# A change to a kernel

A Trainium2 kernel in Tile for eight cores. Each change is traced through the code before it is run; then its result is given, and at the end why.

## The inputs

From the reference program:

~~~python
D_MODEL = 1024
BATCH = 1
SEQ = 1024
DEPTH = 1
RET_HEADS = 4
RET_HEAD_DIM = 128
RET_WIDTH = RET_HEADS * RET_HEAD_DIM
RET_CHUNK = 128
SWA_Q_HEADS = 8
SWA_KV_HEADS = 2
SWA_HEAD_DIM = 64
SWA_WIDTH = SWA_Q_HEADS * SWA_HEAD_DIM
SWA_KV_WIDTH = SWA_KV_HEADS * SWA_HEAD_DIM
WINDOW = 128
MIX_WIDTH = RET_WIDTH + SWA_WIDTH
IN_COLS = 4 * RET_WIDTH + SWA_WIDTH + 2 * SWA_KV_WIDTH
ROPE_THETA = 10000.0
PEER_HEADS = 8
PEER_N_KEYS = 128
PEER_N_EXPERTS = PEER_N_KEYS * PEER_N_KEYS
PEER_QUERY_DIM = 256
PEER_HALF = PEER_QUERY_DIM // 2
PEER_TOPK = 16
PEER_TOKEN_BLOCK = 128
LN_EPS = 1e-5
GN_EPS = 1e-6
ALPHA = (2.0 * DEPTH) ** 0.25
BETA = (8.0 * DEPTH) ** -0.25
NEG_INF = -1e30
kernel_name = "hymba_retnet_swa_peer_deepnorm"
_drawn_inputs = setup_float32
def setup_float32(seed: int = 0) -> dict:
    key = jax.random.key(0)
    ks = jax.random.split(key, 13)
    f32 = jnp.float32
    col_scale = jnp.concatenate([
        jnp.ones((2 * RET_WIDTH,), f32),
        jnp.full((RET_WIDTH,), BETA, f32),
        jnp.ones((RET_WIDTH,), f32),
        jnp.ones((SWA_WIDTH + SWA_KV_WIDTH,), f32),
        jnp.full((SWA_KV_WIDTH,), BETA, f32),
    ])
    x = jax.random.normal(ks[0], (BATCH, SEQ, D_MODEL), f32)
    w_in = jax.random.normal(ks[1], (DEPTH, D_MODEL, IN_COLS), f32) * (D_MODEL ** -0.5) * col_scale
    ret_gn_w = 1.0 + 0.02 * jax.random.normal(ks[2], (DEPTH, RET_WIDTH), f32)
    swa_sinks = 0.5 * jax.random.normal(ks[3], (DEPTH, SWA_Q_HEADS), f32)
    w_out = jax.random.normal(ks[4], (DEPTH, MIX_WIDTH, D_MODEL), f32) * (MIX_WIDTH ** -0.5) * BETA
    ln1_w = 1.0 + 0.02 * jax.random.normal(ks[5], (DEPTH, D_MODEL), f32)
    ln1_b = 0.02 * jax.random.normal(ks[6], (DEPTH, D_MODEL), f32)
    w_pq = jax.random.normal(ks[7], (DEPTH, D_MODEL, PEER_HEADS * PEER_QUERY_DIM), f32) * (D_MODEL ** -0.5)
    peer_sub_keys = jax.random.normal(ks[8], (DEPTH, PEER_HEADS, 2, PEER_N_KEYS, PEER_HALF), f32) * (PEER_HALF ** -0.5)
    peer_u = jax.random.normal(ks[9], (DEPTH, PEER_N_EXPERTS, D_MODEL), f32) * (D_MODEL ** -0.5) * BETA
    peer_v = jax.random.normal(ks[10], (DEPTH, PEER_N_EXPERTS, D_MODEL), f32) * BETA
    ln2_w = 1.0 + 0.02 * jax.random.normal(ks[11], (DEPTH, D_MODEL), f32)
    ln2_b = 0.02 * jax.random.normal(ks[12], (DEPTH, D_MODEL), f32)
    return {"x": x, "w_in": w_in, "ret_gn_w": ret_gn_w, "swa_sinks": swa_sinks, "w_out": w_out,
            "ln1_w": ln1_w, "ln1_b": ln1_b, "w_pq": w_pq, "peer_sub_keys": peer_sub_keys,
            "peer_u": peer_u, "peer_v": peer_v, "ln2_w": ln2_w, "ln2_b": ln2_b}
def setup_float32(seed=0):
    import zlib
    import numpy as np
    out = dict(_drawn_inputs(seed))
    spreads = {}
    factors = {'ret_gn_w': 5.7, 'swa_sinks': 8.0, 'ln2_w': 2.829, 'ln2_b': 2.887}
    for name, (base, spread) in spreads.items():
        noise = np.random.default_rng([zlib.crc32(name.encode()), seed]).standard_normal(out[name].shape)
        drawn = base * np.exp(spread * noise) if base else spread * noise
        out[name] = __import__('jax').numpy.asarray(drawn.astype(out[name].dtype))
    for name, factor in factors.items():
        out[name] = (out[name] * factor).astype(out[name].dtype)
    return out
def setup_inputs():
    return {k: jnp.asarray(v).astype(jnp.bfloat16) for k, v in setup_float32(0).items()}
~~~

## The kernel

This version passes the check below.

~~~python
import numpy as np
import ml_dtypes
import concourse.bass as bass
import concourse.tile as tile
from concourse import mybir
from concourse.kernels.custom_comms.mesh import (
    tile_mesh_allgather_device,
    tile_mesh_alltoall_device,
    tile_mesh_reducescatter_device,
)
F32 = mybir.dt.float32
BF = mybir.dt.bfloat16
U32 = mybir.dt.uint32
ALU = mybir.AluOpType
ACT = mybir.ActivationFunctionType
AX = mybir.AxisListType
GROUPS = [list(range(8))]
P = 128
ALPHA = 2.0 ** 0.25
LN_EPS = 1e-5
GN_EPS = 1e-6
CORES = ("core_a", "core_b", "hbm")
PAIR_ROWS = [16 // (a + 1) for a in range(16)]
PAIR_START = [sum(PAIR_ROWS[:a]) for a in range(16)]
NPAIR = sum(PAIR_ROWS)
NS = 32
ND = P - NS
def input_shard_spec():
    return {
        "peer_v": (None, CORES, None),
    }
def _tables():
    log_g = np.log(1.0 - 2.0 ** (-5.0 - np.arange(4, dtype=np.float64)))
    t = np.arange(P, dtype=np.float64)
    def rope(pos, d):
        inv = 1.0 / (10000.0 ** (np.arange(0, d, 2, dtype=np.float64) / d))
        ang = pos[:, None] * inv[None, :]
        c, s = np.cos(ang), np.sin(ang)
        return np.concatenate([c, c], 1), np.concatenate([-s, s], 1)
    tabs, masks = [], []
    for c in range(8):
        pos = c * P + t
        cr, sr = rope(pos, 128)
        cs, ss = rope(pos, 64)
        cp, sp = rope(pos - P, 64)
        sc = 64 ** -0.5
        vs = np.exp(-(t[:, None] + 1) * log_g[None, :]) * 128 ** -0.5
        send = np.broadcast_to(np.exp(-c * P * log_g)[None, :], (P, 4))
        recv = np.broadcast_to(np.exp(c * P * log_g)[None, :], (P, 4))
        mj = np.broadcast_to((np.arange(8) < c).astype(np.float64)[None, :], (P, 8))
        eps = GN_EPS * np.exp(-2 * (t[:, None] + 1) * log_g[None, :])
        tabs.append(np.concatenate([cr, sr, cs, ss, cs * sc, ss * sc, cp, sp, vs, send, recv, mj, eps], 1))
        rel = (t[:, None] + P) - np.arange(2 * P)[None, :]
        ok = (rel >= 0) & (rel < P)
        if c == 0:
            ok = ok & (np.arange(2 * P)[None, :] >= P)
        masks.append(np.where(ok, 0.0, -1e30))
    f32 = np.stack(tabs).astype(np.float32)
    mask = np.stack(masks).astype(ml_dtypes.bfloat16)
    iota = np.broadcast_to(np.arange(P)[None, :], (P, P))
    start = np.broadcast_to(np.array(PAIR_START)[None, :], (P, 16))
    dstart = np.broadcast_to(np.diff(np.array(PAIR_START), prepend=0)[None, :], (P, 16))
    iota2 = np.repeat(iota, 2, axis=1)
    sel = np.zeros((P, P))
    sel[np.arange(P) % 8, np.arange(P)] = 1.0
    cst = np.concatenate([np.eye(P), np.triu(np.ones((P, P))), iota2, start, dstart, sel], 1).astype(ml_dtypes.bfloat16)
    avg = (np.arange(P)[:, None] // 8 == np.arange(P)[None, :] // 8) / 8.0
    return f32, mask, cst, avg.astype(np.float32)
def bc(ap, axis, n):
    shape = list(ap.shape)
    shape.insert(axis, n)
    return ap.unsqueeze(axis).to_broadcast(shape)
def kernel(tc, ins, outs):
    nc = tc.nc
    x, w_in, w_out, w_pq = ins["x"][0], ins["w_in"][0], ins["w_out"][0], ins["w_pq"][0]
    keys, pu, pv = ins["peer_sub_keys"][0], ins["peer_u"][0], ins["peer_v"][0]
    out = outs[0][0]
    f32_np, mask_np, cst_np, avg_np = _tables()
    NT = f32_np.shape[2]
    t_f32 = nc.inline_tensor(f32_np, "t_f32")
    t_mask = nc.inline_tensor(mask_np, "t_mask")
    t_cst = nc.inline_tensor(cst_np, "t_cst")
    t_avg = nc.inline_tensor(avg_np, "t_avg")
    V, S, G, T = nc.vector, nc.scalar, nc.gpsimd, nc.tensor
    import contextlib
    with contextlib.ExitStack() as es:
        cp = es.enter_context(tc.sbuf_pool(name="cp", bufs=1))
        big = es.enter_context(tc.sbuf_pool(name="big", bufs=1))
        es1 = es.enter_context(contextlib.ExitStack())
        wk = es1.enter_context(tc.sbuf_pool(name="p1", bufs=1))
        p1 = wk
        ps = es.enter_context(tc.psum_pool(name="ps", bufs=1))
        def psum(tag, shape, dt=F32, bufs=2):
            return ps.tile(shape, dt, name=tag, tag=tag, bufs=bufs)
        pid = nc.sync.partition_id()
        prev = nc.sync.snap(nc.s_max(pid - 1, 0)) if hasattr(nc, "s_max") else None
        early = big.tile([P, 8192], BF, name="early", tag="hA")
        wgrp = {}
        for nm, lo, hi in (("rk", 512, 1024), ("rv", 1024, 1536), ("sq", 2048, 2560), ("rq", 0, 512), ("rg", 1536, 2048),
                           ("skv", 2560, 2816)):
            wgrp[nm] = (p1.tile([P, 8, hi - lo], BF, name="w_" + nm, tag="w_" + nm), lo, hi)
        wv = w_in.rearrange("(k p) c -> p k c", p=P)
        def load_win(nm):
            t, lo, hi = wgrp[nm]
            for k in range(0, 8, 4 if nm == "skv" else 2):
                kk = k + (4 if nm == "skv" else 2)
                nc.sync.dma_start(out=t[:, k:kk, :], in_=wv[:, k:kk, lo:hi])
        xo = p1.tile([P, 1024], BF, name="xo")
        nc.sync.dma_start(out=xo[:], in_=x[bass.ds(pid * P, P), :])
        cst = cp.tile([P, cst_np.shape[1]], BF, name="cst")
        nc.sync.dma_start(out=cst[:], in_=t_cst[:, :])
        ident, triu, iota2 = cst[:, 0:128], cst[:, 128:256], cst[:, 256:512].rearrange("p (i u) -> p i u", u=2)
        startT, dstartT, sel = cst[:, 512:528], cst[:, 528:544], cst[0:8, 544:672]
        iota16 = iota2[:, 0:16, 0]
        load_win("rk")
        tab = p1.tile([P, NT], F32, name="tab")
        nc.sync.dma_start(out=tab[:], in_=t_f32[bass.ds(pid, 1), :, :].rearrange("o p n -> p (o n)"))
        o = 0
        def tk(n):
            nonlocal o
            o += n
            return tab[:, o - n:o]
        cr, sr, cs, ss, csq, ssq, cpv, spv = tk(128), tk(128), tk(64), tk(64), tk(64), tk(64), tk(64), tk(64)
        vs, send, recv, mj, epsr = tk(4), tk(4), tk(4), tk(8), tk(4)
        load_win("rv")
        xp = p1.tile([P, 1024], BF, name="xp", tag="xp")
        nc.sync.dma_start(out=xp[:], in_=x[bass.ds(((pid + 7) % 8) * P, P), :])
        load_win("skv")
        maskb = p1.tile([P, 256], BF, name="maskb")
        nc.sync.dma_start(out=maskb[:], in_=t_mask[bass.ds(pid, 1), :, :].rearrange("o p n -> p (o n)"))
        sink = cp.tile([P, 8], BF, name="sink")
        nc.sync.dma_start(out=sink[:], in_=ins["swa_sinks"][0:1, :].to_broadcast([P, 8]))
        load_win("sq")
        load_win("rq")
        gnw = p1.tile([P, 512], BF, name="gnw")
        nc.sync.dma_start(out=gnw[:], in_=ins["ret_gn_w"][0:1, :].to_broadcast([P, 512]))
        load_win("rg")
        wout = p1.tile([P, 8, 1024], BF, name="wout")
        wov = w_out.rearrange("(k p) c -> p k c", p=P)
        for k in (4, 5, 6, 7, 0, 1, 2, 3):
            nc.sync.dma_start(out=wout[:, k, :], in_=wov[:, k, :])
        lnc = cp.tile([8, 4, 128], BF, name="lnc")
        for i, nm in enumerate(("ln1_w", "ln1_b", "ln2_w", "ln2_b")):
            nc.sync.dma_start(out=lnc[:, i, :], in_=ins[nm][0].rearrange("(k p) -> k p", p=P))
        UT = big.tile([P, 16, 8, 128], BF, name="UT", tag="UT")
        ust = []
        for i, nm in enumerate(("rk", "rv", "sq", "rq")):
            ust.append(p1.tile([P, 4, 1024], BF, name=f"ust{i}", tag="w_" + nm))
            for j in range(4):
                nc.sync.dma_start(out=ust[i][:, j, :], in_=pu[bass.ds(pid * 2048 + (4 * i + j) * P, P), :])
        keyn = p1.tile([P, 16, 128], BF, name="keyn", tag="w_skv")
        nc.sync.dma_start(out=keyn[:], in_=keys.rearrange("h q k d -> (h q k) d").rearrange("(p r) d -> p r d", p=P))
        avg = cp.tile([P, P], F32, name="avg")
        nc.sync.dma_start(out=avg[:], in_=t_avg[:, :])
        wpq = big.tile([P, 8, 2048], BF, name="wpq", tag="R3")
        wpv = w_pq.rearrange("(k p) c -> p k c", p=P)
        wpd = []
        for i in range(4):
            for k in range(0, 8, 2):
                wpd.append(nc.sync.dma_start(out=wpq[:, k:k + 2, 512 * i:512 * (i + 1)],
                                             in_=wpv[:, k:k + 2, 512 * i:512 * (i + 1)]))
        halfn = cp.tile([P, 16], F32, name="halfn")
        G.memset(halfn[:], -0.5)
        es_m = es1.enter_context(contextlib.ExitStack())
        ET = mybir.EngineType
        es_m.enter_context(tc.manual_schedule(engines={ET.PE, ET.DVE, ET.Activation}))
        def transpose8(dst, src_ap, eng, n=8):
            tp = psum("tp", [P, n, 128], BF)
            for k in range(n):
                T.transpose(tp[:, k, :], src_ap[:, k * 128:(k + 1) * 128], ident)
            if eng is S:
                S.copy(dst, tp[:])
            else:
                V.tensor_copy(dst, tp[:])
        def ut(i, eng):
            transpose8(UT[:, i, :, :], ust[i // 4][:, i % 4, :], eng)
        xT = p1.tile([P, 8, 128], BF, name="xT")
        transpose8(xT[:], xo[:], V)
        mI = p1.tile([P, 7, 128], BF, name="mI")
        for j in range(7):
            V.tensor_scalar(mI[:, j, :], ident, mj[:, j:j + 1], None, op0=ALU.mult)
        def proj(nm, src):
            t, lo, hi = wgrp[nm]
            pj = psum("pj", [P, 512], F32, bufs=3)
            for k in range(8):
                T.matmul(pj[:, 0:hi - lo], src[:, k, :], t[:, k, :], start=(k == 0), stop=(k == 7))
            return pj
        def rope(dst, src, H, D, ct, st, add=None):
            s4 = src.rearrange("p (h d) -> p h d", h=H)
            hd = D // 2
            t1 = wk.tile([P, H, D], F32, name="rp1", tag="rp1", bufs=2)
            t2 = wk.tile([P, H, D], F32, name="rp2", tag="rp2", bufs=2)
            V.tensor_tensor(t1[:], s4, bc(ct, 1, H), op=ALU.mult)
            V.tensor_tensor(t2[:, :, 0:hd], s4[:, :, hd:D], bc(st[:, 0:hd], 1, H), op=ALU.mult)
            V.tensor_tensor(t2[:, :, hd:D], s4[:, :, 0:hd], bc(st[:, hd:D], 1, H), op=ALU.mult)
            (add or G).tensor_tensor(dst.rearrange("p (h d) -> p h d", h=H), t1[:], t2[:], op=ALU.add)
        rk = p1.tile([P, 512], BF, name="rk")
        pj = proj("rk", xT)
        rope(rk[:], pj[:], 4, 128, cr, sr)
        vn = p1.tile([P, 4, 128], BF, name="vn")
        pj = proj("rv", xT)
        V.tensor_tensor(vn[:], pj[:].rearrange("p (h d) -> p h d", h=4), bc(vs, 2, 128), op=ALU.mult)
        kvp = psum("mm", [P, 512], bufs=3)
        for h in range(4):
            T.matmul(kvp[:, h * 128:(h + 1) * 128], rk[:, h * 128:(h + 1) * 128], vn[:, h, :], start=True, stop=True)
        kvm = p1.tile([P, 512], BF, name="kvm")
        V.tensor_tensor(kvm[:].rearrange("p (h d) -> p h d", h=4), kvp[:].rearrange("p (h d) -> p h d", h=4),
                        bc(send, 2, 128), op=ALU.mult)
        kva = early[:, 0:4096].rearrange("p (a b) -> p a b", a=8)
        tile_mesh_allgather_device(tc, kva, kvm[:], "R p f -> S p R f", replica_groups=GROUPS)
        qkT = p1.tile([P, 8, 128], BF, name="qkT")
        tp = psum("tp", [P, 8, 128], BF)
        for h in range(4):
            T.transpose(tp[:, h, :], rk[:, h * 128:(h + 1) * 128], ident)
        S.copy(qkT[:, 4:8, :], tp[:, 0:4, :])
        xpT = p1.tile([P, 8, 128], BF, name="xpT")
        transpose8(xpT[:], xp[:], S)
        sk = p1.tile([P, 2, 128], BF, name="sk")
        sv = p1.tile([P, 2, 128], BF, name="sv")
        for i, (src, ct, st) in enumerate(((xpT, cpv, spv), (xT, cs, ss))):
            pj = proj("skv", src)
            rope(sk[:, i, :], pj[:, 0:128], 2, 64, ct, st)
            S.copy(sv[:, i, :], pj[:, 128:256])
        sq = p1.tile([P, 512], BF, name="sq")
        pj = proj("sq", xT)
        rope(sq[:], pj[:], 8, 64, csq, ssq, V)
        skT = p1.tile([64, 2, 256], BF, name="skT")
        tp = psum("tp", [64, 8, 128], BF)
        for kvh in range(2):
            for i in range(2):
                T.transpose(tp[:, 2 * kvh + i, :], sk[:, i, kvh * 64:(kvh + 1) * 64], ident)
        S.copy(skT[:].rearrange("p k (i t) -> p (k i) t", i=2), tp[:, 0:4, :])
        mx = cp.tile([P, 8], F32, name="mx")
        nmx = cp.tile([P, 8], F32, name="nmx")
        sm = cp.tile([P, 8], F32, name="sm")
        pT = early[:, 6144:8192].rearrange("p (a b c) -> p a b c", a=8, b=2)
        pbs = {}
        def scores(hh):
            sp = psum("mm", [P, 2, 256], bufs=3)
            for j in range(2):
                h = 2 * hh + j
                T.matmul(sp[:, j, :], sqT[:, h, :], skT[:, h // 4, :], start=True, stop=False)
                T.matmul(sp[:, j, :], ident, maskb[:], start=False, stop=True)
            c = slice(2 * hh, 2 * hh + 2)
            V.tensor_reduce(mx[:, c], sp[:], axis=AX.X, op=ALU.max)
            V.tensor_tensor(mx[:, c], mx[:, c], sink[:, c], op=ALU.max)
            V.tensor_scalar(nmx[:, c], mx[:, c], -1.0, None, op0=ALU.mult)
            pb = wk.tile([P, 2, 256], BF, name="pb", tag="pb", bufs=4)
            for j in range(2):
                h = 2 * hh + j
                S.activation(pb[:, j, :], sp[:, j, :], ACT.Exp, bias=nmx[:, h:h + 1], accum_out=sm[:, h:h + 1])
            pbs[hh] = pb
        def ptrans(hh):
            tp = psum("tp", [P, 8, 128], BF)
            for j in range(2):
                for i in range(2):
                    T.transpose(tp[:, 2 * j + i, :], pbs[hh][:, j, i * 128:(i + 1) * 128], ident)
            V.tensor_copy(pT[:, 2 * hh:2 * hh + 2, :, :].rearrange("p a b t -> p (a b) t"), tp[:, 0:4, :])
        rq = p1.tile([P, 512], BF, name="rq")
        pj = proj("rq", xT)
        sqT = p1.tile([64, 8, 128], BF, name="sqT")
        tp = psum("tp", [64, 8, 128], BF)
        for h in range(8):
            T.transpose(tp[:, h, :], sq[:, h * 64:(h + 1) * 64], ident)
        V.tensor_copy(sqT[:], tp[:])
        rope(rq[:], pj[:], 4, 128, cr, sr, V)
        for hh in range(3):
            scores(hh)
        stp = psum("pj", [P, 512], bufs=3)
        for j in range(7):
            T.matmul(stp[:], mI[:, j, :], kva[:, j, :], start=(j == 0), stop=(j == 6))
        pjg = proj("rg", xT)
        tp = psum("tp", [P, 8, 128], BF)
        for h in range(4):
            T.transpose(tp[:, h, :], rq[:, h * 128:(h + 1) * 128], ident)
        V.tensor_copy(qkT[:, 0:4, :], tp[:, 0:4, :])
        st = p1.tile([P, 4, 128], BF, name="st")
        V.tensor_tensor(st[:], stp[:].rearrange("p (h d) -> p h d", h=4), bc(recv, 2, 128), op=ALU.mult)
        scores(3)
        scp = psum("mm", [P, 4, 128], bufs=3)
        for h in range(4):
            T.matmul(scp[:, h, :], qkT[:, 4 + h, :], qkT[:, h, :], start=True, stop=True)
        scT = p1.tile([P, 4, 128], BF, name="scT")
        V.tensor_tensor(scT[:], scp[:], bc(triu, 1, 4), op=ALU.mult)
        sg = p1.tile([P, 512], F32, name="sg")
        th = wk.tile([P, 512], F32, name="th", tag="rp1", bufs=2)
        ptrans(0)
        ptrans(1)
        es8 = cp.tile([P, 8], F32, name="es8")
        V.tensor_tensor(es8[:], sink[:], mx[:], op=ALU.subtract)
        S.activation(es8[:], es8[:], ACT.Exp)
        yp = psum("mm", [P, 4, 128], bufs=3)
        for h in range(4):
            T.matmul(yp[:, h, :], scT[:, h, :], vn[:, h, :], start=True, stop=False)
            T.matmul(yp[:, h, :], qkT[:, h, :], st[:, h, :], start=False, stop=True)
        S.activation(th[:], pjg[:], ACT.Tanh, scale=0.5)
        gs = cp.tile([P, 4, 6], F32, name="gs")
        ga = cp.tile([P, 4, 2], F32, name="ga")
        grs = cp.tile([P, 4], F32, name="grs")
        for h in range(4):
            V.bn_stats(gs[:, h, :], yp[:, h, :])
        V.tensor_scalar(th[:], th[:], 1.0, 0.5, op0=ALU.add, op1=ALU.mult)
        for h in range(4):
            V.bn_aggr(ga[:, h, :], gs[:, h, :])
        V.tensor_tensor(grs[:], ga[:, :, 1], epsr, op=ALU.add)
        G.tensor_tensor(grs[:], grs[:], halfn[:, 0:4], op=ALU.pow)
        V.tensor_tensor(sg[:], th[:], pjg[:], op=ALU.mult)
        G.tensor_tensor(sg[:], sg[:], gnw[:], op=ALU.mult)
        ptrans(2)
        ptrans(3)
        V.tensor_tensor(sm[:], sm[:], es8[:], op=ALU.add)
        V.reciprocal(sm[:], sm[:])
        for i in range(2):
            ut(i, S)
        ymix = p1.tile([P, 1024], BF, name="ymix", tag="xp")
        yo = psum("mm", [P, 512], bufs=3)
        for h in range(8):
            for i in range(2):
                T.matmul(yo[:, h * 64:(h + 1) * 64], pT[:, h, i, :], sv[:, i, (h // 4) * 64:(h // 4 + 1) * 64],
                         start=(i == 0), stop=(i == 1))
        yr = wk.tile([P, 4, 128], F32, name="yr", tag="rp2", bufs=2)
        V.tensor_tensor(ymix[:, 512:1024].rearrange("p (h d) -> p h d", h=8), yo[:].rearrange("p (h d) -> p h d", h=8),
                        bc(sm[:], 2, 64), op=ALU.mult)
        for h in range(4):
            V.tensor_scalar(yr[:, h, :], yp[:, h, :], ga[:, h, 0:1], grs[:, h:h + 1], op0=ALU.subtract, op1=ALU.mult)
        V.tensor_tensor(ymix[:, 0:512], yr[:].rearrange("p h d -> p (h d)"), sg[:], op=ALU.mult)
        yT = p1.tile([P, 8, 128], BF, name="yT", tag="xpT")
        r1 = cp.tile([P, 1024], F32, name="r1")
        ls = cp.tile([P, 2, 6], F32, name="ls")
        la = cp.tile([P, 2], F32, name="la")
        lr = cp.tile([P, 1], F32, name="lr")
        lnT = cp.tile([P, 2, 8], F32, name="lnT")
        po = [psum("pj", [P, 512], F32, bufs=3) for n in range(2)]
        ut(2, S)
        for half in (1, 0):
            tp = psum("tp", [P, 4, 128], BF)
            for k in range(4):
                kk = 4 * half + k
                T.transpose(tp[:, k, :], ymix[:, kk * 128:(kk + 1) * 128], ident)
            if half:
                S.copy(yT[:, 4:8, :], tp[:])
                ut(3, S)
            else:
                V.tensor_copy(yT[:, 0:4, :], tp[:])
        for n in range(2):
            for k in (4, 5, 6, 7, 0, 1, 2, 3):
                T.matmul(po[n][:], yT[:, k, :], wout[:, k, n * 512:(n + 1) * 512], start=(k == 4), stop=(k == 3))
        for n in range(2):
            rst = V.scalar_tensor_tensor(r1[:, n * 512:(n + 1) * 512], xo[:, n * 512:(n + 1) * 512], ALPHA, po[n][:],
                                   op0=ALU.mult, op1=ALU.add)
            V.bn_stats(ls[:, n, :], r1[:, n * 512:(n + 1) * 512])
            if n == 0:
                rst0 = rst
        tp = psum("tp", [P, 8, 128], BF)
        for i in range(2):
            T.transpose(tp[:, 0, i * 8:(i + 1) * 8], lnc[:, i, :], ident[0:8, 0:8])
        S.copy(lnT[:].rearrange("p a b -> p (a b)"), tp[:, 0, 0:16])
        for i in range(4, 7):
            ut(i, S)
        V.bn_aggr(la[:], ls[:].rearrange("p a b -> p (a b)"))
        V.tensor_scalar(lr[:], la[:, 1:2], LN_EPS, None, op0=ALU.add)
        G.tensor_tensor(lr[:], lr[:], halfn[:, 0:1], op=ALU.pow)
        xn = p1.tile([P, 1024], BF, name="xn", tag="sg")
        for n in range(2):
            V.tensor_scalar(xn[:, n * 512:(n + 1) * 512], r1[:, n * 512:(n + 1) * 512], la[:, 0:1], lr[:],
                            op0=ALU.subtract, op1=ALU.mult)
        hT = cp.tile([P, 8, 128], BF, name="hT")
        tph = [psum("tp", [P, 4, 128], BF) for i in range(2)]
        for k in range(8):
            T.transpose(tph[k // 4][:, k % 4, :], xn[:, k * 128:(k + 1) * 128], ident)
        for k in range(4):
            lasth = V.tensor_scalar(hT[:, k, :], tph[0][:, k, :], lnT[:, 0, k:k + 1], lnT[:, 1, k:k + 1],
                                    op0=ALU.mult, op1=ALU.add)
            S.activation(hT[:, k + 4, :], tph[1][:, k, :], ACT.Identity, scale=lnT[:, 0, k + 4:k + 5],
                         bias=lnT[:, 1, k + 4:k + 5])
        hA = big.tile([P, 8, 1024], BF, name="hA", tag="hA")
        tile_mesh_allgather_device(tc, hA[:], hT[:].rearrange("p k t -> p (k t)"), "R p f -> S p R f", replica_groups=GROUPS)
        hA4 = hA[:].rearrange("p r (k t) -> p r k t", k=8)
        mk = cp.tile([P, 2], BF, name="mk")
        mark = G.tensor_copy(mk[0:1, 0:1], hA[0:1, 7, 1023:1024])
        for i, d in enumerate(wpd):
            if i >= 4:
                tc.add_manual_dep(d.ins, (rst0 if i < 9 else lasth if i < 11 else mark).ins.name,
                                  mybir.DependencyInfo(mybir.DependencyClass.Sync, mybir.DependencyReason.DATA),
                                  reason="leave the queues to the exchange")
        nb1 = cp.tile([P, 1], F32, name="nb1")
        V.scalar_tensor_tensor(nb1[:], la[:, 0:1], -1.0, lr[:], op0=ALU.mult, op1=ALU.mult)
        keyT = cp.tile([P, 16, 128], BF, name="keyT")
        for i in range(2):
            transpose8(keyT[:].rearrange("p q (k r) -> p r (q k)", r=16)[:, 8 * i:8 * i + 8, :],
                       keyn[:, 8 * i:8 * i + 8, :].rearrange("p a b -> p (a b)"), S if i else V)
        for i in range(7, 16):
            ut(i, S if i % 2 else V)
        es_m.close()
        es1.close()
        p2 = es.enter_context(tc.sbuf_pool(name="p2", bufs=1, reuse_waits="tile"))
        wk = p2
        qT = p2.tile([P, 16, 128], BF, name="qT", tag="ob")
        hB = p2.tile([P, 1024], BF, name="hB")
        h4 = p2.tile([P, 8, 4, NS], BF, name="h4", tag="oa")
        V.tensor_copy(h4[:], bc(hT[:, :, ND:P], 2, 4))
        transpose8(hB[:].rearrange("p (k d) -> p k d", k=8), h4[:].rearrange("p k g t -> p (k g t)"), S)
        for b in range(4):
            pj = psum("pj", [P, 4, 128], F32, bufs=3)
            for j in range(4):
                hp = 4 * b + j
                for k in range(8):
                    T.matmul(pj[:, j, :], wpq[:, k, hp * 128:(hp + 1) * 128], hT[:, k, :], start=(k == 0), stop=(k == 7))
            qcopy = S.copy(qT[:, 4 * b:4 * b + 4, :], pj[:])
        sc = p2.tile([P, 16, 128], F32, name="sc", tag="sc")
        for b in range(4):
            pj = psum("mm", [P, 4, 128], F32, bufs=3)
            for j in range(4):
                hp = 4 * b + j
                T.matmul(pj[:, j, :], qT[:, hp, :], keyT[:, hp, :], start=True, stop=True)
            S.copy(sc[:, 4 * b:4 * b + 4, :], pj[:])
        lnp = psum("mm", [P, 4, 128], bufs=3)
        T.matmul(lnp[:], sel, lnc[:], start=True, stop=True)
        lnR = cp.tile([P, 4, 128], F32, name="lnR")
        S.copy(lnR[:], lnp[:])
        rn = S.activation(r1[:], r1[:], ACT.Identity, scale=lr[:], bias=nb1[:])
        tc.add_manual_dep(rn.ins if hasattr(rn, "ins") else rn, (qcopy.ins if hasattr(qcopy, "ins") else qcopy).name,
                          mybir.DependencyInfo(mybir.DependencyClass.NoSync, mybir.DependencyReason.DATA), reason="after the exchange")
        hdram = nc.dram_tensor("hdram", [1024 * P], F32)
        nc.sync.dma_start(out=hdram[:].rearrange("(p f) -> p f", p=P), in_=r1[:])
        hres = cp.tile([P, 8, 128], F32, name="hres")
        nc.sync.dma_start(out=hres[:], in_=hdram[:].rearrange("(j q f) -> q j f", q=P, f=128))
        G.tensor_tensor(hres[:], hres[:], bc(lnR[:, 0, :], 1, 8), op=ALU.mult)
        G.tensor_tensor(hres[:], hres[:], bc(lnR[:, 1, :], 1, 8), op=ALU.add)
        G.tensor_scalar(hres[:], hres[:], ALPHA, 0.0, op0=ALU.mult, op1=ALU.add)
        Vw = big.tile([P, 16, 1024], BF, name="Vw", tag="R3")
        for i in range(4):
            nc.sync.dma_start(out=Vw[:, 4 * i:4 * i + 4, :], in_=pv.rearrange("(i p) d -> p i d", p=P)[:, 4 * i:4 * i + 4, :])
        top = p2.tile([P, 16, 16], F32, name="top")
        idx = p2.tile([P, 16, 16], U32, name="idx")
        for hp in range(16):
            w2 = wk.tile([P, 128], F32, name="w2", tag="w2", bufs=2)
            V.max(top[:, hp, 0:8], sc[:, hp, :])
            V.max_index(idx[:, hp, 0:8], top[:, hp, 0:8], sc[:, hp, :])
            V.match_replace(w2[:], top[:, hp, 0:8], sc[:, hp, :], -3.0e38)
            V.max(top[:, hp, 8:16], w2[:])
            V.max_index(idx[:, hp, 8:16], top[:, hp, 8:16], w2[:])
        top4 = top[:].rearrange("p (h q) k -> p h q k", q=2)
        s1, s2 = top4[:, :, 0, :], top4[:, :, 1, :]
        cand = p2.tile([P, 8, NPAIR], F32, name="cand")
        for a in range(5):
            n, s0 = PAIR_ROWS[a], PAIR_START[a]
            V.tensor_tensor(cand[:, :, s0:s0 + n], s2[:, :, 0:n], s1[:, :, a:a + 1].to_broadcast([P, 8, n]), op=ALU.add)
        V.tensor_tensor(cand[:, :, 36:42].rearrange("p h (a b) -> p h a b", a=3), bc(s1[:, :, 5:8], 3, 2),
                        bc(s2[:, :, 0:2], 2, 3), op=ALU.add)
        V.tensor_tensor(cand[:, :, 42:50], s1[:, :, 8:16], s2[:, :, 0:1].to_broadcast([P, 8, 8]), op=ALU.add)
        tv = p2.tile([P, 8, 16], F32, name="tv")
        posi = p2.tile([P, 8, 16], U32, name="posi")
        for h in range(8):
            w3 = wk.tile([P, NPAIR], F32, name="w3", tag="w3", bufs=2)
            V.max(tv[:, h, 0:8], cand[:, h, :])
            V.max_index(posi[:, h, 0:8], tv[:, h, 0:8], cand[:, h, :])
            V.match_replace(w3[:], tv[:, h, 0:8], cand[:, h, :], -3.0e38)
            V.max(tv[:, h, 8:16], w3[:])
            V.max_index(posi[:, h, 8:16], tv[:, h, 8:16], w3[:])
        ge = p2.tile([P, 8, 16], F32, name="ge")
        gz = p2.tile([P, 8], F32, name="gz")
        V.tensor_tensor(ge[:], tv[:], tv[:, :, 0:1].to_broadcast([P, 8, 16]), op=ALU.subtract)
        S.activation(ge[:], ge[:], ACT.Exp)
        V.tensor_reduce(gz[:], ge[:], axis=AX.X, op=ALU.add)
        V.reciprocal(gz[:], gz[:])
        gate = p2.tile([P, 128], BF, name="gate")
        V.tensor_tensor(gate[:].rearrange("p (h j) -> p h j", h=8), ge[:], bc(gz[:], 2, 16), op=ALU.mult)
        idxf = p2.tile([P, 8, 2, 16], BF, name="idxf")
        V.tensor_copy(idxf[:].rearrange("p h q k -> p (h q) k"), idx[:])
        pos = p2.tile([P, 8, 16], BF, name="pos")
        V.tensor_copy(pos[:], posi[:])
        d1 = p2.tile([P, 8, 16], BF, name="d1")
        V.tensor_copy(d1[:, :, 0:1], idxf[:, :, 0, 0:1])
        V.tensor_tensor(d1[:, :, 1:16], idxf[:, :, 0, 1:16], idxf[:, :, 0, 0:15], op=ALU.subtract)
        cmp = p2.tile([P, 8, 16, 16], BF, name="cmp", tag="ob")
        prod = p2.tile([P, 8, 16, 16], BF, name="prod", tag="oa")
        i1 = p2.tile([P, 8, 16], F32, name="i1")
        i2 = p2.tile([P, 8, 16], F32, name="i2")
        stj = p2.tile([P, 8, 16], F32, name="stj")
        cmpf = cmp[:].rearrange("p h j a -> p (h j) a")
        prodf = prod[:].rearrange("p h j a -> p (h j) a")
        posf = pos[:].rearrange("p h j -> p (h j)")
        V.tensor_tensor(cmpf, bc(posf, 2, 16), bc(startT, 1, 128), op=ALU.is_ge)
        V.tensor_tensor(prodf, cmpf, bc(dstartT, 1, 128), op=ALU.mult)
        V.tensor_reduce(stj[:], prod[:], axis=AX.X, op=ALU.add)
        bj = p2.tile([P, 8, 16], BF, name="bj")
        V.tensor_tensor(bj[:], pos[:], stj[:], op=ALU.subtract)
        V.tensor_tensor(prod[:], cmp[:], bc(d1[:], 2, 16), op=ALU.mult)
        V.tensor_reduce(i1[:], prod[:], axis=AX.X, op=ALU.add)
        V.tensor_tensor(cmpf, bc(bj[:].rearrange("p h j -> p (h j)"), 2, 16), bc(iota16, 1, 128), op=ALU.is_equal)
        V.tensor_tensor(prod[:], cmp[:], bc(idxf[:, :, 1, :], 2, 16), op=ALU.mult)
        V.tensor_reduce(i2[:], prod[:], axis=AX.X, op=ALU.add)
        ib = p2.tile([P, 2, 128], BF, name="ib")
        V.tensor_copy(ib[:, 0, :], i1[:].rearrange("p h j -> p (h j)"))
        V.tensor_copy(ib[:, 1, :], i2[:].rearrange("p h j -> p (h j)"))
        ef = p2.tile([P, 128], F32, name="ef")
        eu = p2.tile([P, 128], U32, name="eu")
        eR = p2.tile([P, NS], U32, name="eR")
        V.scalar_tensor_tensor(ef[:], i1[:].rearrange("p h j -> p (h j)"), 128.0, i2[:].rearrange("p h j -> p (h j)"),
                               op0=ALU.mult, op1=ALU.add)
        V.tensor_copy(eu[:], ef[:])
        for g in range(4):
            nc.sync.dma_start(out=eR[g * NS:(g + 1) * NS, :], in_=eu[ND:P, g * NS:(g + 1) * NS])
        uacc = p2.tile([P, NS], F32, name="uacc")
        uact = p2.tile([P, NS], BF, name="uact")
        ag = p2.tile([P, 128], BF, name="ag")
        V.memset(ag[:], 0.0)
        kT = p2.tile([P, 3, 128], BF, name="kT")
        tp = psum("tp", [P, 8, 128], BF)
        T.transpose(tp[:, 0, :], ib[:, 0, :], ident)
        T.transpose(tp[:, 1, :], ib[:, 1, :], ident)
        T.transpose(tp[:, 2, :], gate[:], ident)
        V.tensor_copy(kT[:], tp[:, 0:3, :])
        NPC = 4
        TP = P // NPC
        Wr, sends = {}, {}
        gx = p2.tile([P, 4, 1024], BF, name="gx", tag="wr3")
        gts = {}
        def gather(lo, hi):
            for i in range(lo, hi):
                if i % 8 < 4:
                    gt = p2.tile([P, 1024], BF, name="gt", tag="gt", bufs=4)[:]
                else:
                    gt = gx[:, i % 4, :]
                G.indirect_dma_start(gt, None, pu[:, :], bass.IndirectOffsetOnAxis(eR[:, i:i + 1], 0))
                gts[i] = gt
        def dots(lo, hi):
            for i in range(lo, hi):
                gt = gts[i]
                if i % 2:
                    V.tensor_tensor(gt, gt, hB[:], op=ALU.mult)
                    S.activation(gt, gt, ACT.Copy, accum_out=uacc[:, i:i + 1])
                else:
                    V.scalar_tensor_tensor(gt, gt, 1.0, hB[:], op0=ALU.mult, op1=ALU.mult,
                                           accum_out=uacc[:, i:i + 1])
        def gathered_gates():
            S.activation(uact[:], uacc[:], ACT.Gelu)
            for g in range(4):
                nc.sync.dma_start(out=ag[ND:P, g * NS:(g + 1) * NS], in_=uact[g * NS:(g + 1) * NS, :])
            V.tensor_tensor(ag[:], ag[:], gate[:], op=ALU.mult)
            tp = psum("tp", [P, 8, 128], BF)
            T.transpose(tp[:, 0, :], ag[:], ident)
            V.tensor_copy(kT[:, 2, ND:P], tp[:, 0, ND:P])
        def gate_block(c):
            wsend = wk.tile([P, 128, TP], BF, name="wsend", tag="sc")
            oa = wk.tile([P, TP // 2, 128, 2], BF, name="oa", tag="oa")
            ob = wk.tile([P, TP // 2, 128, 2], BF, name="ob", tag="ob")
            io = bc(iota2, 1, TP // 2)
            def kx(m):
                return bc(kT[:, m, c * TP:(c + 1) * TP].rearrange("p (t u) -> p t u", u=2), 2, 128)
            V.tensor_tensor(ob[:], io, kx(1), op=ALU.is_equal)
            V.tensor_tensor(oa[:], io, kx(0), op=ALU.is_equal)
            V.tensor_tensor(oa[:], oa[:], kx(2), op=ALU.mult)
            for t0 in range(0, TP, 4):
                wp = psum("mm", [P, 4, 128], F32, bufs=3)
                for u in range(4):
                    t = t0 + u
                    T.matmul(wp[:, u, :], ob[:, t // 2, :, t % 2], oa[:, t // 2, :, t % 2], start=True, stop=True)
                S.copy(wsend[:, :, t0:t0 + 4].rearrange("p i t -> p t i"), wp[:])
            sends[c] = wsend
        def send(c):
            Wr[c] = p2.tile([P, 8, 16 * TP], BF, name=f"wr{c}", tag=f"wr{c}")
            tile_mesh_alltoall_device(tc, Wr[c][:], sends[c][:].rearrange("p (s i) t -> p s (i t)", s=8), replica_groups=GROUPS)
        gG = p2.tile([P, 16, 8, ND], BF, name="gG")
        for i in range(16):
            for g in range(2):
                pj = psum("pj", [P, 512], F32, bufs=3)
                for k in range(8):
                    T.matmul(pj[:, 0:4 * ND].rearrange("p (r t) -> p r t", r=4), UT[:, i, k, :],
                             hA4[:, 4 * g:4 * g + 4, k, 0:ND], start=(k == 0), stop=(k == 7))
                S.activation(gG[:, i, 4 * g:4 * g + 4, :].rearrange("p r t -> p (r t)"), pj[:, 0:4 * ND], ACT.Gelu)
        late = big.tile([P, 8, 1024], BF, name="late", tag="hA")
        yall = big.tile([P, 8, 8, 128], BF, name="yall", tag="UT")
        ov = out.rearrange("(r j p) (c f) -> (p c) r j f", j=8, p=16, f=128)
        ams, parts, ffns, youts = {}, {}, {}, {}
        def mask(j):
            c, off = (16 * j) // TP, (16 * j) % TP
            w4 = Wr[c][:].rearrange("p r (i t) -> p i r t", i=16)[:, :, :, off:off + 16]
            am = late[:, 2 * (j % 2):2 * (j % 2) + 2, :].rearrange("p a (i r t) -> p (a i) r t", i=8, r=8)
            if 16 * j < ND:
                V.tensor_tensor(am, gG[:, :, :, 16 * j:16 * j + 16], w4, op=ALU.mult)
            else:
                V.tensor_copy(am, w4)
            ams[j] = am
        def down(j):
            part = late[:, 4 + j % 2, :]
            for n in range(2):
                op = psum("pj", [P, 512], F32, bufs=3)
                for i in range(16):
                    T.matmul(op[:], ams[j][:, i, :, :].rearrange("p r t -> p (r t)"), Vw[:, i, n * 512:(n + 1) * 512],
                             start=(i == 0), stop=(i == 15))
                S.copy(part[:, n * 512:(n + 1) * 512], op[:])
            ffns[j] = p2.tile([P, 128], BF, name="ffn", tag="ffn", bufs=3)
            tile_mesh_reducescatter_device(tc, ffns[j][:], part, "R (S p) (c f) -> S (p c) f", sizes={"f": 128},
                                           replica_groups=GROUPS)
        def norm2(j, yo_):
            z = p2.tile([P, 128], F32, name="z", tag="z", bufs=2)
            st6 = p2.tile([P, 6], F32, name="st6", tag="st6", bufs=2)
            ma = p2.tile([P, 2], F32, name="ma", tag="ma", bufs=2)
            mv = p2.tile([P, 2], F32, name="mv", tag="mv", bufs=2)
            V.tensor_tensor(z[:], hres[:, j, :], ffns[j][:], op=ALU.add)
            V.bn_stats(st6[:], z[:])
            V.bn_aggr(ma[:], st6[:])
            V.scalar_tensor_tensor(ma[:, 1:2], ma[:, 0:1], ma[:, 0:1], ma[:, 1:2], op0=ALU.mult, op1=ALU.add)
            mp = psum("tp", [P, 2], F32)
            T.matmul(mp[:], avg[:], ma[:], start=True, stop=True)
            V.tensor_copy(mv[:], mp[:])
            nv = p2.tile([P, 1], F32, name="nv", tag="nv", bufs=2)
            V.scalar_tensor_tensor(nv[:], mv[:, 0:1], mv[:, 0:1], mv[:, 1:2], op0=ALU.mult, op1=ALU.subtract)
            V.tensor_scalar(nv[:], nv[:], -1.0, LN_EPS, op0=ALU.mult, op1=ALU.add)
            G.tensor_tensor(nv[:], nv[:], halfn[:, 0:1], op=ALU.pow)
            V.tensor_scalar(z[:], z[:], mv[:, 0:1], nv[:], op0=ALU.subtract, op1=ALU.mult)
            V.tensor_tensor(z[:], z[:], lnR[:, 2, :], op=ALU.mult)
            V.tensor_tensor(yo_, z[:], lnR[:, 3, :], op=ALU.add)
        def store(js, yout):
            ya = yall[:].rearrange("p a b f -> p (a b f)")[:, js[0] * 1024:(js[-1] + 1) * 1024].rearrange("p (r x) -> p r x", r=8)
            tile_mesh_allgather_device(tc, ya, yout[:].rearrange("p j f -> p (j f)"), "R p f -> S p R f",
                                       replica_groups=GROUPS, stream="out")
            for jj, j in enumerate(js):
                nc.sync.dma_start(out=ov[:, :, j, :], in_=ya.rearrange("p r (j f) -> p r j f", f=128)[:, :, jj, :])
        with tc.manual_schedule(engines={ET.DVE, ET.Pool}):
            def dg(lo, hi):
                for i in range(lo, hi):
                    dots(i, i + 1)
                    if i + 8 < NS:
                        gather(i + 8, i + 9)
            def block(c):
                with tc.high_priority():
                    gate_block(c)
            gather(0, 8)
            block(0)
            dg(0, 4)
            send(0)
            dg(4, 8)
            block(1)
            dg(8, 12)
            send(1)
            mask(0)
            dg(12, 16)
            mask(1)
            dg(16, 20)
            block(2)
            down(0)
            dg(20, 24)
            send(2)
            down(1)
            mask(2)
            dg(24, NS)
            mask(3)
            gathered_gates()
            block(3)
            down(2)
            send(3)
            down(3)
            yout = p2.tile([P, 4, 128], BF, name="yout", tag="yout", bufs=2)
            mask(4)
            norm2(0, yout[:, 0, :])
            norm2(1, yout[:, 1, :])
            mask(5)
            norm2(2, yout[:, 2, :])
            norm2(3, yout[:, 3, :])
            store([0, 1, 2, 3], yout)
            down(4)
            mask(6)
            down(5)
            mask(7)
            down(6)
            yout = p2.tile([P, 3, 128], BF, name="yout", tag="yout", bufs=2)
            norm2(4, yout[:, 0, :])
            norm2(5, yout[:, 1, :])
            down(7)
            norm2(6, yout[:, 2, :])
            store([4, 5, 6], yout)
            yout = p2.tile([P, 1, 128], BF, name="yout", tag="yout", bufs=2)
            norm2(7, yout[:, 0, :])
            store([7], yout)
~~~

## The check

Each version is built for the chip and then run in the instruction-level simulator with its race detector on. The run must end, and the outputs must be finite and agree with the reference within bounds. A version can fail by a data race, a semaphore race, a deadlock, NaN or inf, wrong values, a read of memory that it has not written, or a refusal by the build. The simulator fills memory that was never written with NaN and refuses most reads of bytes that still belong to an earlier tile. Tile gives a tile its slot at its first write; tiles of one tag take their slots in the order in which the code first writes them, while other ready work may be reordered; a deadlock over slots is found when the kernel is built. The race detector takes semaphore waits and drains, with what follows from them, as order. Queue order serves between TensorE's matmuls and transposes, except in the row-tile case below; on another engine it does not order a compute instruction's write after an earlier compute instruction's read, whatever the distance. It also counts as data races, when nothing orders them, two engines on one PSUM bank and 32-partition quadrant, reads included; two matmuls from different row tiles of one tiling mode into one bank and quadrant; and two Pool instructions in which different Q7 cores both read or both write the same 16 partitions, the cores being counted from each operand's start partition. A wait on an engine's compute instruction covers its earlier compute instructions. Most reads of SBUF or PSUM bytes last written under another tensor's name are refused, padding included.

## Change 1, to the kernel above

~~~diff
--- before.py
+++ after.py
@@ -58,8 +58,8 @@
     f32 = np.stack(tabs).astype(np.float32)
     mask = np.stack(masks).astype(ml_dtypes.bfloat16)
     iota = np.broadcast_to(np.arange(P)[None, :], (P, P))
-    start = np.broadcast_to(np.array(PAIR_START)[None, :], (P, 16))
-    dstart = np.broadcast_to(np.diff(np.array(PAIR_START), prepend=0)[None, :], (P, 16))
+    start = np.repeat(np.broadcast_to(np.array(PAIR_START)[None, :], (P, 16)), 2, axis=1)
+    dstart = np.repeat(np.broadcast_to(np.diff(np.array(PAIR_START), prepend=0)[None, :], (P, 16)), 2, axis=1)
     iota2 = np.repeat(iota, 2, axis=1)
     sel = np.zeros((P, P))
     sel[np.arange(P) % 8, np.arange(P)] = 1.0
@@ -110,8 +110,8 @@
         cst = cp.tile([P, cst_np.shape[1]], BF, name="cst")
         nc.sync.dma_start(out=cst[:], in_=t_cst[:, :])
         ident, triu, iota2 = cst[:, 0:128], cst[:, 128:256], cst[:, 256:512].rearrange("p (i u) -> p i u", u=2)
-        startT, dstartT, sel = cst[:, 512:528], cst[:, 528:544], cst[0:8, 544:672]
-        iota16 = iota2[:, 0:16, 0]
+        startT, dstartT, sel = cst[:, 512:544], cst[:, 544:576], cst[0:8, 576:704]
+        iota16 = cst[:, 256:288]
         load_win("rk")
         tab = p1.tile([P, NT], F32, name="tab")
         nc.sync.dma_start(out=tab[:], in_=t_f32[bass.ds(pid, 1), :, :].rearrange("o p n -> p (o n)"))
@@ -466,38 +466,46 @@
         V.reciprocal(gz[:], gz[:])
         gate = p2.tile([P, 128], BF, name="gate")
         V.tensor_tensor(gate[:].rearrange("p (h j) -> p h j", h=8), ge[:], bc(gz[:], 2, 16), op=ALU.mult)
-        idxf = p2.tile([P, 8, 2, 16], BF, name="idxf")
-        V.tensor_copy(idxf[:].rearrange("p h q k -> p (h q) k"), idx[:])
-        pos = p2.tile([P, 8, 16], BF, name="pos")
-        V.tensor_copy(pos[:], posi[:])
-        d1 = p2.tile([P, 8, 16], BF, name="d1")
-        V.tensor_copy(d1[:, :, 0:1], idxf[:, :, 0, 0:1])
-        V.tensor_tensor(d1[:, :, 1:16], idxf[:, :, 0, 1:16], idxf[:, :, 0, 0:15], op=ALU.subtract)
-        cmp = p2.tile([P, 8, 16, 16], BF, name="cmp", tag="ob")
-        prod = p2.tile([P, 8, 16, 16], BF, name="prod", tag="oa")
-        i1 = p2.tile([P, 8, 16], F32, name="i1")
-        i2 = p2.tile([P, 8, 16], F32, name="i2")
-        stj = p2.tile([P, 8, 16], F32, name="stj")
-        cmpf = cmp[:].rearrange("p h j a -> p (h j) a")
-        prodf = prod[:].rearrange("p h j a -> p (h j) a")
-        posf = pos[:].rearrange("p h j -> p (h j)")
-        V.tensor_tensor(cmpf, bc(posf, 2, 16), bc(startT, 1, 128), op=ALU.is_ge)
-        V.tensor_tensor(prodf, cmpf, bc(dstartT, 1, 128), op=ALU.mult)
-        V.tensor_reduce(stj[:], prod[:], axis=AX.X, op=ALU.add)
-        bj = p2.tile([P, 8, 16], BF, name="bj")
+        idx2 = p2.tile([P, 16, 16, 2], BF, name="idx2")
+        V.tensor_copy(idx2[:], bc(idx[:], 3, 2))
+        idx2h = idx2[:].rearrange("p (h q) a u -> p h q (a u)", q=2)
+        pos = p2.tile([P, 128], BF, name="pos")
+        V.tensor_copy(pos[:], posi[:].rearrange("p h j -> p (h j)"))
+        d1 = p2.tile([P, 8, 32], BF, name="d1")
+        V.tensor_copy(d1[:, :, 0:2], idx2h[:, :, 0, 0:2])
+        V.tensor_tensor(d1[:, :, 2:32], idx2h[:, :, 0, 2:32], idx2h[:, :, 0, 0:30], op=ALU.subtract)
+        cmpt = p2.tile([P, 4096], BF, name="cmpt", tag="ob")
+        cmp = cmpt[:, 0:2048].rearrange("p (m a u) -> p m a u", a=16, u=2)
+        prod = p2.tile([P, 64, 16, 2], BF, name="prod", tag="oa")
+        ib = p2.tile([P, 2, 128], BF, name="ib")
+        stj = p2.tile([P, 128], BF, name="stj")
+        tr = [cmpt[:, 4096 - 256 * n:4096 - 128 * n].rearrange("p (m a u) -> p m a u", a=n, u=2) for n in (8, 4, 2)]
+        cmpf = cmp.rearrange("p m a u -> p m (a u)")
+        cmph = cmp.rearrange("p (h m) a u -> p h m (a u)", h=8)
+        prodf = prod[:].rearrange("p m a u -> p m (a u)")
+        prodh = prod[:].rearrange("p (h m) a u -> p h m (a u)", h=8)
+        def pairs(ap):
+            return bc(ap.rearrange("p (m u) -> p m u", u=2), 2, 16)
+        def total(dst):
+            src = prod[:]
+            for t in tr:
+                V.tensor_tensor(t, src[:, :, 0::2, :], src[:, :, 1::2, :], op=ALU.add)
+                src = t
+            V.tensor_tensor(dst.rearrange("p (m u) -> p m u", u=2), src[:, :, 0, :], src[:, :, 1, :], op=ALU.add)
+        V.tensor_tensor(cmp, pairs(pos[:]), bc(startT.rearrange("p (a u) -> p a u", u=2), 1, 64), op=ALU.is_ge)
+        V.tensor_tensor(prodf, cmpf, bc(dstartT, 1, 64), op=ALU.mult)
+        total(stj[:])
+        bj = p2.tile([P, 128], BF, name="bj")
         V.tensor_tensor(bj[:], pos[:], stj[:], op=ALU.subtract)
-        V.tensor_tensor(prod[:], cmp[:], bc(d1[:], 2, 16), op=ALU.mult)
-        V.tensor_reduce(i1[:], prod[:], axis=AX.X, op=ALU.add)
-        V.tensor_tensor(cmpf, bc(bj[:].rearrange("p h j -> p (h j)"), 2, 16), bc(iota16, 1, 128), op=ALU.is_equal)
-        V.tensor_tensor(prod[:], cmp[:], bc(idxf[:, :, 1, :], 2, 16), op=ALU.mult)
-        V.tensor_reduce(i2[:], prod[:], axis=AX.X, op=ALU.add)
-        ib = p2.tile([P, 2, 128], BF, name="ib")
-        V.tensor_copy(ib[:, 0, :], i1[:].rearrange("p h j -> p (h j)"))
-        V.tensor_copy(ib[:, 1, :], i2[:].rearrange("p h j -> p (h j)"))
+        V.tensor_tensor(prodh, cmph, bc(d1[:], 2, 8), op=ALU.mult)
+        total(ib[:, 0, :])
+        V.tensor_tensor(cmp, pairs(bj[:]), bc(iota16.rearrange("p (a u) -> p a u", u=2), 1, 64), op=ALU.is_equal)
+        V.tensor_tensor(prodh, cmph, bc(idx2h[:, :, 1, :], 2, 8), op=ALU.mult)
+        total(ib[:, 1, :])
         ef = p2.tile([P, 128], F32, name="ef")
         eu = p2.tile([P, 128], U32, name="eu")
         eR = p2.tile([P, NS], U32, name="eR")
-        V.scalar_tensor_tensor(ef[:], i1[:].rearrange("p h j -> p (h j)"), 128.0, i2[:].rearrange("p h j -> p (h j)"),
+        V.scalar_tensor_tensor(ef[:], ib[:, 0, :], 128.0, ib[:, 1, :],
                                op0=ALU.mult, op1=ALU.add)
         V.tensor_copy(eu[:], ef[:])
         for g in range(4):
@@ -528,7 +536,7 @@
         def dots(lo, hi):
             for i in range(lo, hi):
                 gt = gts[i]
-                if i % 2:
+                if i % 2 and i < 16:
                     V.tensor_tensor(gt, gt, hB[:], op=ALU.mult)
                     S.activation(gt, gt, ACT.Copy, accum_out=uacc[:, i:i + 1])
                 else:
@@ -584,7 +592,7 @@
                 V.tensor_copy(am, w4)
             ams[j] = am
         def down(j):
-            part = late[:, 4 + j % 2, :]
+            part = late[:, 4 + j % 4, :]
             for n in range(2):
                 op = psum("pj", [P, 512], F32, bufs=3)
                 for i in range(16):
@@ -634,44 +642,41 @@
             send(0)
             dg(4, 8)
             block(1)
+            mask(0)
             dg(8, 12)
             send(1)
-            mask(0)
-            dg(12, 16)
             mask(1)
-            dg(16, 20)
+            dg(12, 20)
             block(2)
             down(0)
             dg(20, 24)
             send(2)
+            mask(2)
             down(1)
-            mask(2)
             dg(24, NS)
             mask(3)
             gathered_gates()
+            mask(4)
             block(3)
             down(2)
+            down(3)
+            mask(5)
             send(3)
-            down(3)
-            yout = p2.tile([P, 4, 128], BF, name="yout", tag="yout", bufs=2)
-            mask(4)
-            norm2(0, yout[:, 0, :])
-            norm2(1, yout[:, 1, :])
-            mask(5)
-            norm2(2, yout[:, 2, :])
-            norm2(3, yout[:, 3, :])
-            store([0, 1, 2, 3], yout)
+            youts = [p2.tile([P, n, 128], BF, name=f"yout{i}", tag=f"yout{i}") for i, n in enumerate((4, 3, 1))]
             down(4)
+            norm2(0, youts[0][:, 0, :])
+            norm2(1, youts[0][:, 1, :])
             mask(6)
             down(5)
+            norm2(2, youts[0][:, 2, :])
+            norm2(3, youts[0][:, 3, :])
             mask(7)
+            store([0, 1, 2, 3], youts[0])
             down(6)
-            yout = p2.tile([P, 3, 128], BF, name="yout", tag="yout", bufs=2)
-            norm2(4, yout[:, 0, :])
-            norm2(5, yout[:, 1, :])
+            norm2(4, youts[1][:, 0, :])
+            norm2(5, youts[1][:, 1, :])
             down(7)
-            norm2(6, yout[:, 2, :])
-            store([4, 5, 6], yout)
-            yout = p2.tile([P, 1, 128], BF, name="yout", tag="yout", bufs=2)
-            norm2(7, yout[:, 0, :])
-            store([7], yout)
+            norm2(6, youts[1][:, 2, :])
+            store([4, 5, 6], youts[1])
+            norm2(7, youts[2][:, 0, :])
+            store([7], youts[2])
~~~

### Trace

**1. The diff in order.**
- `_tables`: `start` and `dstart` double to 32 columns each. `cst` widens by 32.
- Slices of `cst`: `startT`, `dstartT`, `sel` and `iota16` move.
- PEER index block: `idx2`, `cmpt` (tag `ob`), `prod` (tag `oa`), bf16 `stj` and `ib`. Tree adds replace `tensor_reduce`.
- `dots`: odd `i` from 16 on takes the DVE form.
- `down`: `part` becomes `late[:, 4 + j % 4, :]`.
- Schedule: masks, downs, `send(3)` and norms move. `yout` becomes three tiles under separate tags.

**2. Table columns.** The widths are 128 + 128 + 256 + 32 + 32 + 128 = 704. `startT` is 512:544, `dstartT` 544:576 and `sel` 576:704. `iota16 = cst[:, 256:288]` holds 0,0,1,1,…,15,15. All of it is written by the one `cst` DMA.

**3. Shapes in the index block.** `pairs(pos[:])` goes [P,64,2] → [P,64,16,2]. The start table becomes [P,64,16,2] and `cmp` is [P,64,16,2]. In `prodh`, `bc(d1[:], 2, 8)` is [P,8,8,32], matching `h m (a u)` with eight pairs per head. `idx2h` is [P,8,2,32]; each head owns rows 2h and 2h+1 of `idx2`, as before. `d1` takes a lag of two columns, which is one index in doubled layout, and columns 0:2 are seeded. The shapes agree.

**4. Do the `tr` scratch views collide with `cmp`?** `cmp` is columns 0:2048. For n=8 the view is 2048:3072, which is 64·8·2 = 1024 columns. For n=4 it is 3072:3584, and for n=2 it is 3584:3840. They are disjoint. `cmpt` is 8192 bytes, and `ob` in `gate_block` is already 16·128·2·2 = 8192 bytes, so the slot does not grow.

**5. Is bf16 exact here?** Start differences sum to at most 49. For `i1`, each tree node adds adjacent differences: a segment that includes entry 0 telescopes to an index at most 127, any other to a difference of two indices. A cut by `is_ge` only shortens a prefix. The one-hot sum for `i2` stays at most 127. All are integers below 256, exact in bf16. `ef` is fp32 with values up to 16383. Nothing rounds.

**6. `dots`.** For i = 17, 19, … the fused DVE form writes `uacc[:, i:i+1]`, the same instruction as the even trips. All 32 columns are still written before `Gelu`.

**7. `part` slots.** j = 0..7 gives rows 4,5,6,7,4,5,6,7 of the eight in `late`. The am views use rows 0..3. In bounds and disjoint.

**8. Which rows does each mask take?** The unchanged line is `am = late[:, 2 * (j % 2):2 * (j % 2) + 2, :]`, so even j uses rows 0:2 and odd j rows 2:4. There are only two am buffers. `ams[j]` is a view of `late`, not a fresh tile, so no pool slot guards it. The new order is then:
- mask(0) rows 0:2; mask(1) rows 2:4; down(0) reads 0:2.
- mask(2) rows 0:2, after down(0). Clean. down(1) reads 2:4.
- mask(3) rows 2:4, after down(1). Clean.
- `mask(4)` rows 0:2, after `gathered_gates()`. The last content is mask(2)'s. Has down(2) been traced? No: `mask(4)`, `block(3)`, `down(2)` is the printed order.

**9. Following that.** `down(2)` multiplies `ams[2][:, i, :, :]`, which addresses rows 0:2 of `late`. Tile derives dependencies from program order, so down(2)'s matmuls wait for mask(4), the latest writer, and read its data. mask(4) has c = 64 // 32 = 2 and off = 0. Since 64 < ND = 96 it writes `gG[:, :, :, 64:80]` times `Wr[2]`. So `ffns[2]` is the FFN sum of token columns 64..79, added by norm2(2) to the residual `hres[:, 2, :]` of columns 32..47. down(4) reads the same rows again before mask(6), so `ffns[4]` is right and `ffns[2]` duplicates it.

**10. Would a race or a stale read be reported instead?** mask(4) is an ordered overwrite of mask(2)'s bytes, and down(2) an ordered read of bytes written under the same tensor `late`. The values are finite. Neither tile ownership nor initialization is violated. The error is in the numbers: sixteen tokens of each 128 get another token's FFN output.

**11. The other mask moves.** mask(5), rows 2:4, follows down(3), reader of mask(3). mask(6) follows down(4), and mask(7) follows down(5). Each has its `Wr` sent before it: mask(0) after send(0), mask(2) after send(1), mask(4) after send(2), mask(6) after send(3). mask(0) ahead of `dg(8, 12)` only makes DVE wait for send(0) and `gG`; gathers 8..15 are already issued. No cycle shows there.

**12. The `ffn` slots, `bufs=3`.** ffn3 reuses ffn0, whose reader is norm2(0)'s first add. ffn4 reuses ffn1, whose reader is norm2(1)'s first add. Now `down(4)` stands before `norm2(0...)`. norm2(1)'s add follows all of norm2(0) on DVE, and norm2(0) needs its `G.tensor_tensor(nv…pow)` on Pool. Pool order is fixed here by `manual_schedule(engines={ET.DVE, ET.Pool})`. If the reduce-scatter puts its wait for the ffn4 slot on Pool, that pow stands behind it and a cycle closes. The engine it uses is inside `tile_mesh_reducescatter_device`, which is not printed. This stays a real possibility, not a finding. down(5) has no such cycle: ffn5 needs norm2(2)'s add, and norm2(1)'s pow is ahead of down(5) on Pool.

**13. `youts` and `wr3`.** The three tiles total (4+3+1)·128·2 = 2048 bytes, against 2·1024 before. Every column is written by its norm2 before `store`. `send(3)` takes tag `wr3` after `gx`'s last reader in `dg(24, NS)`.

**14. Weighing.** The table layout, tree sums and part rows close. The certain fault on any schedule that runs is mask(4) overwriting `late[:, 0:2, :]` before down(2) consumes mask(2)'s data. A build-time deadlock through the third `ffn` slot would be met earlier, but rests on unprinted lines. The forecast is finite but wrong outputs for tokens 32..47 of each core's block.

Verdict before the run: it gives wrong values (chance of passing: 3 in 100).

### Result

The version deadlocked.

~~~text
concourse.bass_interp.DeadlockException: Deadlock detected!
Tile ffn_2152 (needed by I-2154, InstRemoteDMABroadcastHostgenTriggerAnt from custom_comms/mesh.py::135) is waiting for a slot of tag 'ffn' (without tag= or offset=, a tile's tag is its name) of pool 'p2' (bufs=3); all of that tag's slots are held by ffn_1939, ffn_2055, ffn_2098.
If the tiles on a line above must be live at the same time, raise bufs= for their tag or give some of them another tag.
Core 0, ins I-2155, InstRegisterAlu from custom_comms/mesh.py::135 deadlocked waiting for instruction I-2154, InstRemoteDMABroadcastHostgenTriggerAnt from custom_comms/mesh.py::135 to start in instruction I-2155
Core 0, ins I-2157, InstRemoteDMABroadcastHostgenTriggerAnt from custom_comms/mesh.py::144 deadlocked waiting for instruction I-2154, InstRemoteDMABroadcastHostgenTriggerAnt from custom_comms/mesh.py::135 to complete in instruction I-2157
Core 0, ins I-2157, InstRemoteDMABroadcastHostgenTriggerAnt from custom_comms/mesh.py::144 deadlocked waiting for instruction I-2155, InstRegisterAlu from custom_comms/mesh.py::135 to start in instruction I-2157
Core 0, ins I-2158, InstRemoteWaitInc from custom_comms/mesh.py::156 deadlocked waiting for instruction I-2154, InstRemoteDMABroadcastHostgenTriggerAnt from custom_comms/mesh.py::135 to complete in instruction I-2158
Core 0, ins I-2158, InstRemoteWaitInc from custom_comms/mesh.py::156 deadlocked waiting for instruction I-2157, InstRemoteDMABroadcastHostgenTriggerAnt from custom_comms/mesh.py::144 to complete in instruction I-2158
Core 0, ins I-2173, InstTensorTensor from kernel.py::620 deadlocked waiting for instruction I-2158, InstRemoteWaitInc from custom_comms/mesh.py::156 to start in instruction I-2173
Core 0, ins I-2174, InstTensorScalarPtr from kernel.py::621 deadlocked waiting for instruction I-2173, InstTensorTensor from kernel.py::620 to complete in instruction I-2174
[cut]
~~~

## Trying a fix

Step 12's cycle: `ffn_2152` is the tile of `down(4)`, the held `ffn_1939` that of `down(1)`. I-2173 (line 620) is the pow of `norm2(0)`, behind Pool's I-2158. A fourth slot is needed. Steps 8 and 9's overwrite needs `mask(4)` after `down(2)`.

~~~diff
--- before.py
+++ after.py
@@ -600,5 +600,5 @@
                              start=(i == 0), stop=(i == 15))
                 S.copy(part[:, n * 512:(n + 1) * 512], op[:])
-            ffns[j] = p2.tile([P, 128], BF, name="ffn", tag="ffn", bufs=3)
+            ffns[j] = p2.tile([P, 128], BF, name="ffn", tag="ffn", bufs=4)
             tile_mesh_reducescatter_device(tc, ffns[j][:], part, "R (S p) (c f) -> S (p c) f", sizes={"f": 128},
                                            replica_groups=GROUPS)
@@ -657,7 +657,7 @@
             mask(3)
             gathered_gates()
-            mask(4)
             block(3)
             down(2)
+            mask(4)
             down(3)
             mask(5)
~~~

With four slots, `down(4)` waits only for the first add of `norm2(0)`, which needs no later Pool work; `down(5)` waits for `norm2(1)`, already ahead of it. `mask(4)` now overwrites rows that `down(2)` has read. The slot costs 256 bytes a partition, less than the 512 that the new index tiles free. The remaining risk is a semaphore race or wait among the four reduce-scatters now allowed in flight, in code that is not printed. Chance of passing: 80 in 100.

The patched version passed the check.

The run confirms that the patched version builds and gives right values; it was not run on a chip. Four slots cure the cycle, for 256 bytes a partition. The second hunk keeps the wanted order of data but gives up `mask(4)` ahead of `block(3)` and `down(2)`. No run tested either hunk alone, so the need for the second rests on steps 8 and 9 and not on a run. Moving `down(4)` behind `norm2(1...)` would also open the cycle, undoing part of the change.

## Why change 1 failed

The rule that decides the case comes from the code and the message: a slot's release must not lie behind the instruction that needs the slot, in an order fixed by hand. Before the change `bufs=3` was enough, because `norm2(0...)` to `norm2(3...)` were printed ahead of `down(4)`.

The second fault has its own rule. Views of one tile get no slot of their own, and Tile keeps the program order of their conflicting accesses, so a refill printed before a read of the same rows is what that read gets.

On a chip. The build stops while the instructions are being ordered, so no program exists and nothing reaches a chip.

The trace in hindsight. Step 12 traced the right cycle, then called it "a real possibility, not a finding", and step 14 ranked it below a fault that needs a finished build. The Trainium skill's GPSIMD Engine Reference says that the engine can issue the instruction that triggers a collective. With `manual_schedule` naming `ET.Pool`, and `down(4)` printed before `norm2(0...)`, that made the cycle the stronger forecast. Step 14 itself noted that it "would be met earlier".

Steps 8 and 9 name a second fault that holds in the printed code. Its wrong values were never seen, since the build stopped first. The patched version removes it by moving `mask(4)` behind `down(2)`, a move that does not touch the slot cycle.

To carry over. When a change moves an allocation from a rotating tag ahead of the readers that free its slots, follow the release of the slot it reuses through every engine whose order is fixed by hand, and see whether that release stands behind the allocation's own user. A cycle found at build time outranks wrong values that need a run.
